# A change to a kernel

A Trainium2 kernel in raw Bass. Each change is traced through the code before it is run; then its result is given, and at the end why.

## The inputs

From the reference program:

~~~python
D_MODEL = 1024
BATCH = 1
SEQ = 512
DEPTH = 2
DEC_BATCH = 8
DEC_SEQ = 8
PAST_LEN = 512
PAGE_SIZE = 128
HEAD_DIM = 64
ML_HEADS = 4
RW_HEADS = 4
NSA_HEADS = 8
NSA_KV_HEADS = 2
NSA_GROUP = NSA_HEADS // NSA_KV_HEADS
ML_WIDTH = ML_HEADS * HEAD_DIM
RW_WIDTH = RW_HEADS * HEAD_DIM
NSA_WIDTH = NSA_HEADS * HEAD_DIM
KV_WIDTH = NSA_KV_HEADS * HEAD_DIM
MIX_WIDTH = ML_WIDTH + RW_WIDTH + NSA_WIDTH
ML_CHUNK = 64
ML_CONV = 4
ML_NORM_EPS = 1e-6
RW_LORA_W = 64
RW_LORA_A = 64
RW_LORA_G = 128
RW_GN_EPS = 64e-5
CMP_LEN = 32
CMP_STRIDE = 16
CMP_HID = 128
SEL_BLOCK = 64
SEL_TOPN = 8
WINDOW = 512
Q_BLOCK = 64
ROPE_THETA = 10000.0
D_FF = 2816
N_EXPERTS = 8
TOP_K = 2
D_EXP = 1408
RMS_EPS = 1e-6
NEG = -1e30
SEL_NEG = -1e9
FORCE_BONUS = 1e3
ML_COLS = 4 * ML_WIDTH + 2 * ML_HEADS
RW_COLS = 3 * RW_WIDTH + RW_LORA_W + RW_LORA_A + RW_LORA_G
NSA_COLS = NSA_WIDTH + 6 * KV_WIDTH + 3 * NSA_HEADS
N_IN = ML_COLS + RW_COLS + NSA_COLS
~~~

The reference program's inputs, by name, type and shape:

~~~text
x_prompt: float32 [1, 512, 1024]
x_sample: float32 [8, 8, 1024]
cache_nsa_kv: float32 [2, 40, 128, 4, 2, 64]
cache_win_kv: float32 [2, 8, 512, 2, 2, 64]
state_mlstm_C: float32 [2, 8, 4, 64, 64]
state_mlstm_n: float32 [2, 8, 4, 64]
state_mlstm_m: float32 [2, 8, 4]
state_mlstm_conv: float32 [2, 8, 3, 512]
state_rwkv_S: float32 [2, 8, 4, 64, 64]
state_rwkv_shift: float32 [2, 8, 1024]
page_table: int32 [8, 4]
norm_mix_w: float32 [2, 1024]
w_in: float32 [2, 1024, 3360]
ml_conv_w: float32 [2, 4, 512]
ml_conv_b: float32 [2, 512]
ml_b_i: float32 [2, 4]
ml_b_f: float32 [2, 4]
ml_norm_w: float32 [2, 256]
rw_mu: float32 [2, 1024]
rw_w0: float32 [2, 256]
rw_w2: float32 [2, 64, 256]
rw_a0: float32 [2, 256]
rw_a2: float32 [2, 64, 256]
rw_g2: float32 [2, 128, 256]
rw_k_k: float32 [2, 256]
rw_k_a: float32 [2, 256]
rw_r_k: float32 [2, 4, 64]
rw_ln_w: float32 [2, 256]
rw_ln_b: float32 [2, 256]
nsa_cmp_pos: float32 [2, 2, 32, 64]
nsa_cmp_w1: float32 [2, 2, 2048, 128]
nsa_cmp_w2: float32 [2, 2, 128, 64]
w_out: float32 [2, 1024, 1024]
norm_ffn_w: float32 [2, 1024]
ffn_w1: float32 [1, 1024, 2816]
ffn_w3: float32 [1, 1024, 2816]
ffn_w2: float32 [1, 2816, 1024]
moe_router: float32 [1, 1024, 8]
moe_w1: float32 [1, 8, 1024, 1408]
moe_w3: float32 [1, 8, 1024, 1408]
moe_w2: float32 [1, 8, 1408, 1024]
norm_final_w: float32 [1024]
~~~

## The kernel

This version passes the check below. Parts that the changes do not touch are left out, as marked.

~~~python
from contextlib import ExitStack
import numpy as np
import concourse.bass as bass
from concourse import mybir
F32 = mybir.dt.float32
F32R = mybir.dt.float32r
I32 = mybir.dt.int32
BF16 = mybir.dt.bfloat16
ALU = mybir.AluOpType
ACT = mybir.ActivationFunctionType
AX = mybir.AxisListType
P = 128
D = 1024
KD = D // P
SEQ = 512
# ... lines 16 to 21 left out
TILES = [(i * P, P) for i in range(PT)] + [(SEQ, NS_TOK)]
# ... lines 23 to 25 left out
HD = 64
CMP = 31
# ... lines 28 to 37 left out
RING = 11
# ... lines 39 to 44 left out
CNQ, CCK, CCV, CSK, CSV, CWK, CWV, CGATE = 16, 20, 21, 22, 23, 24, 25, 26
# ... lines 46 to 125 left out
def table_layout():
    at, col = {}, 0
    for k, v in tables().items():
        at[k] = (col, v.shape[0], v.shape[1])
# ... lines 130 to 146 left out
        self.buf, self.at, self.end = buf, start, end
    def take(self, *dims):
        n = int(np.prod(dims))
        assert self.at + n <= self.end, (self.at, n, self.end)
        v = self.buf[:, self.at:self.at + n]
        self.at += n
        if len(dims) == 2:
            v = v.rearrange("p (a b) -> p a b", b=dims[1])
        elif len(dims) == 3:
            v = v.rearrange("p (a b c) -> p a b c", b=dims[1], c=dims[2])
        elif len(dims) == 4:
            v = v.rearrange("p (a b c d) -> p a b c d", b=dims[1], c=dims[2], d=dims[3])
        return v
def build(nc, A):
    with ExitStack() as ctx:
# ... lines 162 to 172 left out
        def S(name):
            if name not in sems:
                part = name.startswith(FIRST)
                if name.startswith("moe_") and FFN_ONLY:
                    sems[name] = S(FFN_ONLY.pop())
                    return sems[name]
                if part or name.startswith(SECOND):
                    if used[part] == len(shared):
                        shared.append(ctx.enter_context(nc.semaphore(f"part_{len(shared)}")))
                    sems[name] = shared[used[part]]
                    used[part] += 1
                else:
                    sems[name] = ctx.enter_context(nc.semaphore(name))
            return sems[name]
# ... lines 187 to 195 left out
        def put_at(name, n_, at, dt=F32, rows=P):
            return nc.alloc_sbuf_tensor_at(name, [rows, n_], dt, offset=4 * at)
# ... lines 198 to 206 left out
        ident_h = put_at("ident_h", P, half_at, BF16)
        tri_h = put_at("tri_h", P, half_at + 64, BF16)
        head_h = put_at("head_h", 16, half_at + 128, BF16)
        stat_h = put_at("stat_h", 4 * 48, half_at + 136, BF16)
# ... lines 211 to 220 left out
        ps_buf = ctx.enter_context(nc.psum_tensor("ps_buf", [P, 8, 512], F32))
# ... lines 222 to 241 left out
        def tb(name, rows=None, lo=0):
            c, r, w = TAB[name]
            return tab[lo:(rows or r), c:c + w]
        ident = tb("ident")
        x = x_buf[:, :].rearrange("p (k t) -> p k t", t=T)
        hmix = n_buf[:, :].rearrange("p (k t) -> p k t", t=T)
# ... lines 248 to 251 left out
        cols = cols_buf[:, :].rearrange("p (k t) -> p k t", t=T)
# ... lines 253 to 258 left out
        n64 = sm.take(40)
# ... lines 260 to 266 left out
        gates = sm.take(5, 24)
# ... lines 268 to 280 left out
        assert sm.at <= 1400
        def V(name, k=0, lo=0, hi=P):
            c = VEC[name] + k
            return vec[lo:hi, c:c + 1]
        def bank(i, n=512, rows=P):
            return ps_buf[0:rows, i, 0:n]
# ... lines 287 to 299 left out
        RWPAD_AT = sp1.at - 8 * (1 + SEQ + NB * 9)
        R = cols_buf[:, CNQ * T:(CNQ + 8) * T].rearrange("p (k t) -> p k t", t=T)
        RU = cols[0:4, CGATE, :]
        RI = cols[32:36, CGATE, :]
        rows_sp = Space(arena, sp1.at, XL_AT)
# ... lines 305 to 312 left out
        pads = Space(arena, RWPAD_AT, sp1.at)
        rg = pads.take(2, T)
        rcumx = pads.take(2, T)
        RW_AT_ARENA = pads.at
# ... lines 317 to 324 left out
        GT = sp2.take(5, P)
# ... lines 326 to 355 left out
        def kr(j, i, which, n, lo=0, hi=P):
            o = 2 * TILES[i][0] + which * n
            return KR[lo:hi, j, o:o + n]
# ... lines 359 to 365 left out
        cvbd = sp4.take(2, 4 * HD)
# ... lines 367 to 371 left out
        after_cmp = Space(arena, sp4.at, ARENA)
        rtmp = sp4.take(T)
        rtmp2 = sp4.take(2 * P)
        sp5 = Space(arena, 0, 9 * 1024 + 256 + 4096 + 4 * 9 * CMP)
        lo_c = Space(cols_buf, 4 * T, CNQ * T)
        skq = [sp5.take(4, 512), lo_c.take(4, 512)]
        wkq = [sp5.take(4, 512), lo_c.take(4, 512)]
# ... lines 379 to 385 stand in the diff
        Cb = sp5b.take(4, 32)
        PTc = sp5b.take(4, P)
# ... lines 388 to 404 stand in the diff
        zero_buf = cols_buf[:, 2 * FC * T + 2 * T:2 * FC * T + 2 * T + D]
        htmp = Space(cols_buf, 2 * FC * T, NCH * T).take(2, T)
        def raw(slot, nk):
            return arena[:, slot * UNIT:slot * UNIT + nk * P]
        def part(slot, which, nk, size=UNIT):
            a = (2 * slot + which) * size
            return whl_buf[:, a:a + nk * P]
        def split_hi(a, slot, src, nk, size, *sig):
            a(nc.scalar.copy(part(slot, 0, nk, size), src), *sig)
# ... lines 414 to 420 left out
        def wide(b, w, m, start=True, stop=True, rows=P):
            for a_ in range(2):
                last = nc.tensor.matmul(ps_buf[0:rows, b + a_, 0:HALF], w, m[:, a_ * HALF:(a_ + 1) * HALF],
                                        start=start, stop=stop)
            return last
        def unit_products(slot, nk, size, xh, xl, b, before=None):
# ... lines 427 to 440 left out
        def norm_act(a, tag, rs, final=False):
# ... lines 442 to 453 left out
            if not final:
                for k in range(KD):
                    ac.wait_ge(S(tag + "_scaled"), k + 1)
                    a(ac.copy(XH[:, k, :], ntmp[:, k % 3, :]), S(tag + "_hi"))
# ... lines 458 to 463 left out
        def norm_dve(v, tag, rs, w, final=False):
# ... lines 465 to 471 left out
            v(ve.reciprocal(rs, rs))
            for k in range(KD + 1):
                if k < KD:
                    dst = hmix[:, k, :] if final else ntmp[:, k % 3, :]
# ... lines 476 to 517 left out
        def proj_act(a):
            for p_ in range(NCH):
# ... lines 520 to 526 left out
                if c >= CNQ + 8 and c < CGATE:
                    nc.scalar.wait_ge(S("rw_ready"), 1)
                if c < 4 or 8 <= c < 16:
                    pad, k, h = (qkpad, c, 3) if c < 4 else (rwpad, c - 8, 1)
                    a(nc.scalar.copy(pad[:, k, h:h + HALF], bank(b, HALF)))
                    a(nc.scalar.copy(pad[:, k, h + HALF:h + SEQ], bank(b + 1, rest)))
                    a(nc.scalar.copy(pad_s(pad, k, h, h), s64), S("proj_out"))
                elif c == CGATE:
                    a(nc.scalar.activation(halves(cols[:, c, :]), two(b), ACT.Identity, bias=V("gb")), S("proj_out"))
                elif CNQ <= c < CNQ + 4:
                    a(nc.scalar.mul(halves(cols[:, c, :]), two(b), SCALE), S("proj_out"))
                else:
                    a(nc.scalar.copy(halves(cols[:, c, :]), two(b)), S("proj_out"))
# ... lines 540 to 604 left out
        def onehot(h, n):
            return ident[0:4, h:h + 1].to_broadcast([4, n])
        def pairsel(j, lo=0):
            return tb(f"pair{j}", lo + 4, lo)
# ... lines 609 to 615 left out
        def rows_first_dve(v):
            ve = nc.vector
            ve.wait_ge(S("proj_out"), 1)
            v(ve.tensor_copy(r(RF), cols[32:36, CGATE, :]))
# ... lines 620 to 744 left out
        def ml_act(a):
            ac = nc.scalar
            for i, (t0, n) in enumerate(TILES):
                ac.wait_ge(S("ml_logd"), i + 1)
                ac.wait_ge(S("ml_spread_out"), 1)
                for h in range(4):
                    idx = (h % 2) * 2 + h // 2
                    a(ac.activation(DT[0:n, idx * n:idx * n + n], ps_buf[0:n, 0, h * n:h * n + n], ACT.Exp,
                                    bias=GT[0:n, i, h:h + 1]))
# ... lines 754 to 959 left out
        def rw_pe():
            pe = nc.tensor
            rounds = [0, 0]
            for group in RW_GROUPS:
                for s_, i in enumerate(group):
                    t0, n = TILES[i]
# ... lines 966 to 970 left out
                    for b, m, sig in ((0, nbt, "rw_prods"), (2, kht, "rw_prods2")):
                        for h in range(4):
                            j, f = h // 2, h % 2
                            lo, hi = 64 * f, 64 * f + 64
# ... lines 975 to 1039 left out
        def rw_tile_pe(i, s_):
            pe = nc.tensor
            t0, n = TILES[i]
# ... lines 1043 to 1107 left out
        def rw_act(a):
            for i, (t0, n) in enumerate(TILES):
                nc.scalar.wait_ge(S("rw_y"), i + 1)
                a(nc.scalar.copy(HB[0:n, 1, i, :].rearrange("p (j c) -> p j c", j=2), ps_buf[0:n, 4:6, 0:P]), S("rw_tile"))
        def rw_dve(v):
# ... lines 1113 to 1115 left out
            for group in RW_GROUPS:
                n, L = TILES[group[0]][1], levels(group[0])
                mask = tb("rwp" if n == P else "rws", n)[:, 0:2 * n].unsqueeze(1).to_broadcast([n, 2, 2 * n])
                def lev(k):
                    return tb("lev", n)[:, P * k:P * k + n].unsqueeze(1).to_broadcast([n, 4, n])
# ... lines 1121 to 1126 left out
                for s_, i in enumerate(group):
# ... lines 1128 to 1130 left out
                    v(ve.tensor_tensor(q4(Dt[s_]), q4(Dt[s_]), ident[0:n, 0:n].unsqueeze(1).to_broadcast([n, 4, n]), ALU.add),
# ... lines 1132 to 1165 left out
        def rw_tile_dve(v, i):
            ve = nc.vector
            t0, n = TILES[i]
            def spread(dst, j, which, sig):
                v(ve.tensor_tensor(dst, kr(j, 4, which, 64).unsqueeze(1).to_broadcast([P, NB, 64]),
# ... lines 1171 to 1193 left out
            if i == 4:
                for j in range(2):
                    if j:
                        ve.wait_ge(S("rw_add"), 1)
                    for m, src in ((umask, XU[0:64, 1, P * j:P * j + P]), (vmask, TK[0:64, 4, 512 + P * j:512 + P * j + P])):
                        v(ve.tensor_tensor(m[0:64], src.unsqueeze(1).to_broadcast([64, NB, P]),
                                           tb("segsb", 64).unsqueeze(2).to_broadcast([64, NB, P]), ALU.mult))
# ... lines 1201 to 1205 left out
                for j in range(2):
# ... lines 1207 to 1209 left out
                    v(ve.tensor_tensor(S0s[:, j], S0s[:, j], prod[:, j, 4:12].unsqueeze(2).to_broadcast([P, NB, P]), ALU.mult))
                ve.sem_inc(S("rw_final"), 1)
        def head_norm_step(v, m, k):
            ve = nc.vector
            hb = h_buf[:, 1280 * m:1280 * m + 1280].rearrange("p (g d) -> p g d", d=HD)
            mean, var = n64[:, 20 * m:20 * m + 20], n64b[:, 20 * m:20 * m + 20]
            if k == 1:
                v(ve.tensor_reduce(mean, hb, AX.X, ALU.add))
                v(ve.tensor_scalar(mean, mean, 1.0 / HD, None, ALU.mult))
            if k == 2:
                v(ve.tensor_tensor(hb, hb, mean.unsqueeze(2).to_broadcast([P, 20, HD]), ALU.subtract))
            if k == 3:
                v(ve.tensor_tensor(hsq, hb, hb, ALU.mult))
            if k == 4:
                v(ve.tensor_reduce(var, hsq, AX.X, ALU.add))
                v(ve.tensor_scalar(var, var, 1.0 / HD, 64e-5 if m else 1e-6, ALU.mult, ALU.add), S("hn_var"))
            if k == 6:
                ve.wait_ge(S("hn_root"), m + 1)
                v(ve.reciprocal(var, var))
                v(ve.tensor_tensor(hb, hb, var.unsqueeze(2).to_broadcast([P, 20, HD]), ALU.mult), S("hn_done"))
        def hn_dve(v, m):
            ve = nc.vector
            for j in range(2):
                ve.wait_ge(S("hn_T"), 2 * (1 - m) + j + 1)
                for a0, b0 in ((0, SEQ), (SEQ, T)):
                    b = bank(2 * j + (a0 > 0), b0 - a0)
                    o = hmix[:, 2 * m + j, a0:b0]
                    if m == 0:
                        v(ve.scalar_tensor_tensor(o, b, V("mlw", j), cols[:, CO + j, a0:b0], ALU.mult, ALU.mult))
                    else:
                        v(ve.tensor_scalar(o, b, V("lnw", j), V("lnb", j), ALU.mult, ALU.add))
                        v(ve.tensor_tensor(o, o, rcumx[:, j, a0:b0], ALU.add))
                        v(ve.tensor_tensor(o, o, rg[:, j, a0:b0], ALU.mult))
# ... lines 1243 to 1247 left out
        def hn_pe(m):
# ... lines 1249 to 1251 left out
            for j in range(2):
                for i, (t0, n) in enumerate(TILES):
                    o = ps_buf[:, 2 * j, t0:t0 + n] if i < 4 else ps_buf[:, 2 * j + 1, 0:n]
                    last = pe.transpose(o, HB[0:n, m, i, P * j:P * j + P], ident[0:n, 0:n])
                last.then_inc(S("hn_T"), 1)
        ROPED = [(CNQ, 0), (CNQ + 1, 1), (CNQ + 2, 2), (CNQ + 3, 3), (CSK, None), (CWK, None)]
        def cmp_pe():
            pe = nc.tensor
            def rope_pe(r_):
                if r_ >= 2:
                    pe.wait_ge(S("rope_out"), r_ - 1)
                wide(4 + 2 * (r_ % 2), tb("rot"), cols[:, ROPED[r_][0], :]).then_inc(S("rope_rot"), 1)
# ... lines 1264 to 1272 left out
            for w, c in enumerate((CSV, CWV)):
                for i, (t0, n) in enumerate(TILES):
                    o = ps_buf[0:n, 4 + 2 * w, i * P:i * P + P] if i < 4 else ps_buf[0:n, 5 + 2 * w, 0:P]
                    last = pe.transpose(o, cols[:, c, t0:t0 + n], ident)
# ... lines 1277 to 1279 left out
            for q in range(2):
                last = pe.matmul(ps_buf[:, 5, 256 + 24 * q:280 + 24 * q], rtmp2[64:88, P * q:P * q + P], ident[64:88, 64:88],
# ... lines 1282 to 1295 left out
        def cmp_act(a):
            ac = nc.scalar
            a(ac.activation(cols[64:88, CGATE, :], cols[64:88, CGATE, :], ACT.Sigmoid))
            for i in range(4):
                a(ac.copy(rtmp2[64:88, 0:256].rearrange("p (b i t) -> p b i t", i=4, t=TS)[:, :, i, :],
                          cols[64:88, CGATE, SEQ:T].rearrange("p (b t) -> p b t", t=TS)), S("at_gspread"))
            for u in (2, 3):
# ... lines 1303 to 1310 stand in the diff
                for i in range(4):
                    s_ = cols[:, CNQ + i, SEQ:T] if src is None else qrot[:, i, SEQ:T]
                    dst = qrs[:, w, :].rearrange("p (b i t) -> p b i t", i=4, t=TS)[:, :, i, :]
                    a(ac.copy(dst, s_.rearrange("p (b t) -> p b t", t=TS)))
            for u in range(2):
                ac.wait_ge(S("cmp_sum"), u + 1)
                a(ac.activation(hid[:, u, :], hid[:, u, :], ACT.Silu, bias=posb[:, u:u + 1]), S("cmp_silu"))
        def cmp_dve(v):
            ve = nc.vector
            for r_, (c, q) in enumerate(ROPED):
                ve.wait_ge(S("rope_rot"), r_ + 1)
                b = 4 + 2 * (r_ % 2)
                dst = cols[:, c, :] if q is None else qrot[:, q, :]
                v(ve.tensor_tensor(halves(rtmp), two(b), halves(tb("sin")), ALU.mult))
# ... lines 1325 to 1331 stand in the diff
                v(ve.tensor_tensor(sg24, ps_buf[:, 5, 256 + 24 * q:280 + 24 * q], tb("rowi"), ALU.mult))
                v(ve.tensor_reduce(sgate[:, q, :, :], sg24.rearrange("p (g i k) -> p g k i", g=2, i=4), AX.X, ALU.add),
                  *([S("at_rows_out")] if q else []))
            for u in range(2):
                ve.wait_ge(S("cmp_hid"), u + 1)
                hidden_sum_dve(v, u, S("cmp_sum"))
            ve.wait_ge(S("cmp_kv"), 1)
            for g in range(2):
                v(ve.tensor_copy(ckT[64 * g:64 * g + 64, 0:9 * CMP], ps_buf[64 * g:64 * g + 64, g, 0:9 * CMP]))
                v(ve.tensor_copy(cvt[0:CMP, :, g, :], ps_buf[0:CMP, 2 + g, :].rearrange("p (s d) -> p s d", s=8)))
                for h in range(4):
# ... lines 1343 to 1364 stand in the diff
                              start=True, stop=False)
                for g in range(2):
                    last = pe.matmul(ps_buf[:, b + g, n - P:n], ident_h[:, :], tri_h[:, :], start=False, stop=True)
                last.then_inc(S("at_scores"), 1)
            def chunk(u, c, b, at, first=False):
                w, h = HEADS[u]
                n = SEQ - P * c
                for g in range(2):
                    lo = 64 * g
# ... lines 1374 to 1384 stand in the diff
            def score_set(u, m):
                k = 3 * u + m
                b = set_banks(k)
                w, h = HEADS[u]
                if k >= 2:
                    pe.wait_ge(S("at_exp"), k - 1)
                if m == 0:
                    last = chunk(u, 0, b, 0, u == 0)
                elif m == 1:
# ... lines 1394 to 1418 stand in the diff
                    for g in range(2):
                        lo = 64 * g
                        last = pe.matmul(ps_buf[:, 4 + g, P * i + 32 * h:P * i + 32 * h + 32],
                                         cols[lo:lo + 64, CNQ + h, P * i:P * i + P],
                                         ckT[lo:lo + 64, 8 * CMP:9 * CMP + 1], start=True, stop=True)
            last.then_inc(S("at_c_scores"), 1)
            for s_ in range(len(PAIRS)):
                pair_scores(s_)
                if s_ == C_TURN:
                    pe.wait_ge(S("at_c_p"), 1)
                    for g in range(2):
                        for i in range(PT):
# ... lines 1431 to 1464 stand in the diff
            for u in range(len(HEADS)):
                for m in range(3):
                    b = set_banks(3 * u + m)
# ... lines 1468 to 1490 stand in the diff
                return Pc[:, g].rearrange("p (i h) k -> p i h k", i=4)
            v(ve.memset(mrow_h[:, :], 0.0), S("at_clear"))
            ve.wait_ge(S("at_c_scores"), 1)
            for g in range(2):
                v(ve.tensor_tensor(c_view(g), bank(4 + g).rearrange("p (i h k) -> p i h k", i=4, h=4), c_rows("cma"), ALU.add))
            v(ve.tensor_reduce(ctop, Pc, AX.X, ALU.max))
            v(ve.tensor_tensor(Pc, Pc, ctop.unsqueeze(3).to_broadcast([P, 2, 16, 32]), ALU.subtract), S("at_c_max"))
# ... lines 1498 to 1502 left out
            v(ve.tensor_reduce(ctot, Pc, AX.X, ALU.add))
            v(ve.tensor_scalar(ctot, ctot, 1e-30, None, ALU.max))
            v(ve.reciprocal(ctot, ctot))
            for g in range(2):
                v(ve.tensor_tensor(ctot[:, g].rearrange("p (i h) -> p i h", i=4),
                                   ctot[:, g].rearrange("p (i h) -> p i h", i=4), gates[:, 0:4, 12 * g:12 * g + 12:3], ALU.mult))
# ... lines 1509 to 1533 stand in the diff
        def sa_pe():
            pe = nc.tensor
            def scores(u):
                br, q, g = SU[u]
                lo = 64 * g
                kq, kc = (skq, CSK) if br == 1 else (wkq, CWK)
# ... lines 1540 to 1547 left out
                for b in range(4):
                    pe.matmul(ps_buf[32 * b:32 * b + 32, k, 0:512], qrs[lo:lo + 64, 1, 128 * q + 32 * b:128 * q + 32 * b + 32],
                              kq[q][lo:lo + 64, b, :], start=True, stop=True)
                pe.matmul(bank(k + 1, 64), qrs[lo:lo + 64, 1, 128 * q:128 * q + 128], cols[lo:lo + 64, kc, SEQ:T],
                          start=True, stop=True).then_inc(S("sa_scores"), 1)
            def turn(u):
# ... lines 1554 to 1556 left out
                for c in range(4):
                    pe.transpose(ps_buf[:, 4, P * c:P * c + P], Sb[:, u % 3, P * c:P * c + P], ident)
                pe.transpose(ps_buf[0:64, 5, 0:P], Sb[:, u % 3, SEQ:T], ident).then_inc(S("sa_T"), 1)
            def weigh(u):
                br, q, g = SU[u]
                lo = 64 * g
                vq, vt = (svq, svt) if br == 1 else (wvq, wvt)
                pe.wait_ge(S("sa_PT"), u + 1)
                if u >= 2:
                    pe.wait_ge(S("sa_acc"), u - 1)
                for c in range(4):
                    for b in range(4):
                        pe.matmul(ps_buf[32 * b:32 * b + 32, 6 + u % 2, 0:64], PTb[:, u % 3, c, 32 * b:32 * b + 32],
                                  vq[q][:, b, c, lo:lo + 64], start=c == 0, stop=False)
                for b in range(4):
                    last = pe.matmul(ps_buf[32 * b:32 * b + 32, 6 + u % 2, 0:64], PTb[0:64, u % 3, 4, 32 * b:32 * b + 32],
                                     vt[0:64, lo:lo + 64], start=False, stop=True)
                last.then_inc(S("sa_pv"), 1)
            for g, q in CU:
                lo = 64 * g
                for b in range(4):
                    last = pe.matmul(ps_buf[32 * b:32 * b + 32, 6 + g, 32 * q:32 * q + CMP],
                                     qrs[lo:lo + 64, 0, 128 * q + 32 * b:128 * q + 32 * b + 32],
                                     ckT[lo:lo + 64, CMP * (4 * q + b):CMP * (4 * q + b) + CMP], start=True, stop=True)
# ... lines 1581 to 1583 left out
            for m in range(4):
                last = pe.transpose(ps_buf[0:CMP, 6, P * m:P * m + P], Cb[:, m, 0:CMP], ident)
# ... lines 1586 to 1598 left out
            for s_ in range(2, NSU + 2):
# ... lines 1600 to 1605 left out
                weigh(s_ - 2)
            pe.wait_ge(S("sa_acc"), NSU)
            for q in range(2):
                last = pe.transpose(ps_buf[:, 6, P * q:P * q + P], osamp[:, q, :], ident)
            last.then_inc(S("sa_oT"), 1)
        def sa_act(a):
            ac = nc.scalar
            def turned(u):
# ... lines 1614 to 1616 left out
                a(ac.copy(PTb[:, u % 3, 0:4, :], bank(4).rearrange("p (c t) -> p c t", t=P)))
                a(ac.copy(PTb[0:64, u % 3, 4, :], ps_buf[0:64, 5, 0:P]), S("sa_PT"))
            def exponentials(u):
                ac.wait_ge(S("sa_max"), u + 1)
                a(ac.activation(Sb[:, u % 3, :], Sb[:, u % 3, :], ACT.Exp, bias=stat[:, u % 4, 1:2],
                                accum_out=stat[:, u % 4, 2:3]), S("sa_exp"))
            ac.wait_ge(S("sa_c_max"), 1)
            a(ac.activation(Cb[:, :, 0:CMP], Cb[:, :, 0:CMP], ACT.Exp), S("sa_c_exp"))
            exponentials(0)
            ac.wait_ge(S("sa_c_T"), 1)
            a(ac.copy(PTc[0:CMP, :, :], ps_buf[0:CMP, 6, :].rearrange("p (m t) -> p m t", m=4)), S("sa_c_PT"))
# ... lines 1628 to 1631 left out
        def sa_dve(v):
            ve = nc.vector
            def masked(u):
# ... lines 1635 to 1639 left out
                if br == 1:
                    v(ve.tensor_tensor(w[:, 0:512].rearrange("p (s k) -> p s k", s=8),
                                       bank(k).rearrange("p (s k) -> p s k", s=8),
                                       kbias[:, 2 * g + q, :].unsqueeze(2).to_broadcast([P, 8, HD]), ALU.add))
                else:
                    v(ve.tensor_copy(w[:, 0:512], bank(k)))
                    v(ve.tensor_tensor(w[:, 0:8], w[:, 0:8], tb("winm"), ALU.add))
                v(ve.tensor_tensor(w[:, SEQ:T], bank(k + 1, 64), tb("newm")[:, 64 * q:64 * q + 64], ALU.add))
                v(ve.tensor_reduce(stat[:, u % 4, 1:2], w, AX.X, ALU.max, negate=True), S("sa_max"))
            def add(u):
# ... lines 1650 to 1652 left out
                v(ve.reciprocal(st[:, 3:4], st[:, 2:3]))
# ... lines 1654 to 1656 left out
                v(ve.scalar_tensor_tensor(o, bank(6 + u % 2, 64), st[:, 3:4], o, ALU.mult, ALU.add), S("sa_acc"))
            def rows4(w, n):
                return w.unsqueeze(2).to_broadcast([P, 4, n])
            rank = tb("rank")[:, 0:6].unsqueeze(1).to_broadcast([P, 4, 6])
# ... lines 1661 to 1663 left out
            for g in range(2):
                v(ve.tensor_reduce(cmax[:, 2 * g:2 * g + 2], raw_c[g], AX.X, ALU.max))
            for g in range(2):
                v(ve.tensor_tensor(Cb[:, 2 * g:2 * g + 2, 0:CMP], raw_c[g],
                                   cmax[:, 2 * g:2 * g + 2].unsqueeze(2).to_broadcast([P, 2, CMP]), ALU.subtract),
# ... lines 1669 to 1671 left out
            v(ve.tensor_reduce(csum, Cb[:, :, 0:CMP], AX.X, ALU.add))
            v(ve.reciprocal(csum, csum))
# ... lines 1674 to 1677 left out
            for g in range(2):
                v(ve.tensor_tensor(osamp[:, :, 64 * g:64 * g + 64],
                                   ps_buf[:, 7, 128 * g:128 * g + 128].rearrange("p (q d) -> p q d", q=2),
                                   sgate[:, :, g, 0].unsqueeze(2).to_broadcast([P, 2, HD]), ALU.mult))
            ve.wait_ge(S("sa_c_same"), 1)
            v(ve.tensor_copy(imps, ps_buf[:, 6, 64:100].rearrange("p (m k) -> p m k", m=4)), S("sa_c_done"))
            v(ve.tensor_reduce(ifew, imps[:, :, 1:7], AX.X, ALU.min))
            v(ve.tensor_tensor(iw, imps[:, :, 1:7], rows4(ifew, 6), ALU.is_equal))
            v(ve.tensor_tensor(iw, iw, rank, ALU.mult))
            v(ve.tensor_reduce(ifew, iw, AX.X, ALU.max))
# ... lines 1688 to 1694 left out
            for q in range(2):
                for h in range(4):
                    v(ve.tensor_copy(hmix[:, 4 + h, SEQ + 32 * q:SEQ + 32 * q + 32].rearrange("p (b t) -> p b t", t=TS),
# ... lines 1698 to 1706 left out
        def wo_act(a, turned=False):
            for k in range(KD):
                if k >= 2:
                    nc.scalar.wait_ge(S("wo_x"), k - 1)
                a(nc.scalar.copy(split_v[:, k % 2, :], hmix[:, k, :]), S("wo_x_hi"))
# ... lines 1712 to 1735 left out
        def wo_dve(v, sets=3):
            ve = nc.vector
            for k in range(KD):
                ve.wait_ge(S("wo_x_hi"), k + 1)
                v(ve.tensor_tensor(XL[:, k, :], hmix[:, k, :], split_v[:, k % 2, :].bitcast(F32), ALU.subtract))
# ... lines 1741 to 1937 left out
        def high_part(n):
            at = 2048 * (n % 2)
            return high_bufs[n // 2 % 2][:, at:at + unit_cols(n % BLOCK_UNITS)]
        def low_part(n):
            at = 2048 * (n % RING)
# ... lines 1943 to 2048 left out
        def moe_act():
            ac = nc.scalar
            def silu(b, g):
# ... lines 2052 to 2055 left out
                ac.activation(SE[:, gi % 2, 0:n], bank(2 * (gi % 2), n), ACT.Silu).then_inc(S("moe_silu"), 1)
            def turned(b, g):
                gi = 3 * b + g
                ac.wait_ge(S("moe_hT"), gi + 1)
                ac.copy(HTH[:, 4 * g:4 * g + FG[g] // P, :],
                        bank(4 + gi % 2, FG[g]).rearrange("p (f t) -> p f t", t=P)).then_inc(S("moe_ht"), 1)
            def high(n):
                if n < BLOCK_UNITS * NBK:
# ... lines 2064 to 2067 left out
                    ac.copy(high_part(n), ring[:, 2048 * slot:2048 * slot + unit_cols(n % BLOCK_UNITS)])\
# ... lines 2069 to 2073 left out
            for b in range(NBK):
# ... lines 2075 to 2089 left out
                ac.copy(YB[:, b % 2, :].rearrange("p (h c) -> p h c", h=2), ps_buf[:, 6:8, 0:512]).then_inc(S("moe_y"), 1)
                ac.wait_ge(S("moe_y"), b + 1)
                ac.dma_start(A["ys"][P * b:P * b + P], YB[:, b % 2, :]).then_inc(S(f"moe_ys_{b % 2}"), 16)
        def moe_dve(v):
            ve = nc.vector
            nffn = vec[:, VEC["nffn"]:VEC["nffn"] + KD]
            def xbt(b):
# ... lines 2097 to 2099 left out
                v(ve.tensor_tensor(XBT, src, nffn.unsqueeze(2).to_broadcast([P, KD, P]), ALU.mult))
                v(ve.tensor_copy(XBH[:, b % 2], XBT))
                v(ve.tensor_tensor(XBL[:, b % 2], XBT, XBH[:, b % 2].bitcast(F32), ALU.subtract), S("moe_xbt"))
            def low(n):
                if n < BLOCK_UNITS * NBK:
                    ve.wait_ge(S("moe_hi"), n + 1)
                    at = 2048 * (n % RING)
                    ve.tensor_tensor(low_part(n), ring[:, at:at + unit_cols(n % BLOCK_UNITS)], high_part(n).bitcast(F32),
# ... lines 2108 to 2111 left out
            def turned_low(b, g):
                gi = 3 * b + g
                ve.wait_ge(S("moe_ht"), gi + 1)
                f = slice(4 * g, 4 * g + FG[g] // P)
                ve.tensor_tensor(HTL[:, f, :], bank(4 + gi % 2, FG[g]).rearrange("p (f t) -> p f t", t=P),
                                 HTH[:, f, :].bitcast(F32), ALU.subtract).then_inc(S("moe_htl"), 1)
            def gated(b, g):
# ... lines 2119 to 2122 left out
                ve.tensor_tensor(HE[:, gi % 2, 0:n], SE[:, gi % 2, 0:n], bank(2 * (gi % 2) + 1, n), ALU.mult)\
# ... lines 2124 to 2142 left out
        def fin_dve(v):
            ve = nc.vector
            ve.wait_ge(S("moe_wfin"), 16)
            for i in range(5):
# ... lines 2147 to 2154 left out
                v(ve.reciprocal(frs[0:n, i:i + 1], frs[0:n, i:i + 1]))
                v(ve.scalar_tensor_tensor(XT[0:n, i, :], XT[0:n, i, :], frs[0:n, i:i + 1], WFIN[0:n, :], ALU.mult, ALU.mult),
                  S("moe_fin"))
        def fin_act(a):
            ac = nc.scalar
            for i in range(5):
                n = tok(i)
                ac.wait_ge(S("moe_added"), i + 1)
                a(ac.activation(sq_buf[0:n, 0:D], XT[0:n, i, :], ACT.Square, accum_out=fsum[0:n, i:i + 1]), S("moe_fsum"))
# ... lines 2164 to 2230 left out
        def clear(tag):
# ... lines 2232 to 2235 left out
            else:
                own = {s.num for n, s in sems.items() if not n.startswith(("g_", "layer_", "half_"))}
# ... lines 2238 to 2258 left out
        with nc.Block() as block:
            @block.vector
            def _(eng):
# ... lines 2262 to 2266 left out
                eng.wait_ge(S("g_in"), 48)
                g0 = Chain(eng, S("g_chain_dve"))
                g0(nc.vector.memset(gates, 0.0))
                g0(nc.vector.tensor_copy(mlp_h[:, :], tb("mlp")))
                g0(nc.vector.tensor_copy(mls_h[:, :], tb("mls")[:, 0:NS_TOK]))
                g0(nc.vector.tensor_copy(ident_h[:, :], ident))
                g0(nc.vector.tensor_copy(tri_h[:, :], tb("tri")))
# ... lines 2274 to 2279 stand in the diff
                        v = Chain(eng, S("dve_chain"))
                        eng.wait_ge(S("small_in"), 48)
                        norm_dve(v, "mix_norm", rstd, lambda k: V("nmix", k))
                    proj_dve(v, l)
                    meet(eng, "dve")
                    ml_dve(v)
# ... lines 2286 to 2398 left out
            def _(eng):
# ... lines 2400 to 2469 left out
                for i, (t0, n) in enumerate(TILES):
                    eng.wait_ge(S("moe_fin"), i + 1)
                    eng.dma_start(A["o_y"][t0:t0 + n], XT[0:n, i, :]).then_inc(S("g_y"), 16)
# ... lines 2473 to 2489 left out
def pack(inp):
# ... lines 2491 to 2493 left out
    at, w = table_layout()
# ... lines 2495 to 2503 left out
    cols = np.array(in_columns())
# ... lines 2505 to 2624 left out
~~~

## The check

Each version is built for the chip and then run in the instruction-level simulator with its race detector on. The run must end, and the outputs must be finite and agree with the reference within bounds. A version can fail by a data race, a semaphore race, a deadlock, NaN or inf, wrong values, a read of memory that it has not written, or a refusal by the build. The simulator fills memory that was never written with NaN and refuses most reads of bytes that still belong to an earlier tile. The race detector takes semaphore waits and drains, with what follows from them, as order. Queue order serves between TensorE's matmuls and transposes, except in the row-tile case below; on another engine it does not order a compute instruction's write after an earlier compute instruction's read, whatever the distance. It also counts as data races, when nothing orders them, two engines on one PSUM bank and 32-partition quadrant, reads included; two matmuls from different row tiles of one tiling mode into one bank and quadrant; and two Pool instructions in which different Q7 cores both read or both write the same 16 partitions, the cores being counted from each operand's start partition. A wait on an engine's compute instruction covers its earlier compute instructions. Most reads of SBUF or PSUM bytes last written under another tensor's name are refused, padding included.

## Change 1, to the kernel above

~~~diff
--- before.py
+++ after.py
@@ -379,7 +379,7 @@
         svq = [sp5.take(4, PAGES, P), lo_c.take(4, PAGES, P)]
         wvq = [sp5.take(4, 4, P), after_cmp.take(4, 4, P)]
         PTs = sp5.take(2, 2, 1280)
-        gsb = sp5.take(2, 512)
+        sp5.take(1024)
         sp5b = Space(arena, 4 * 2048, 9 * 1024 + 256 + 4096 + 4 * 9 * CMP)
         Sb = sp5b.take(3, T)
         PTb = sp5b.take(3, 5, P)
@@ -388,17 +388,19 @@
         phase1 = Space(arena, 4 * 2048, 4 * 2048 + 2 * 2 * 1280)
         Pc = phase1.take(2, 16, 32)
         PcT = phase1.take(2, SEQ)
-        scaled = lo_c.take(512)
+        phase1.take(512)
+        unused = phase1.take(SEQ)
+        lo_c.take(512)
         early = Space(cols_buf, lo_c.at - 512, lo_c.at)
         negmax = early.take(4, 16)
         maxrest = early.take(4, 16)
         ctop = early.take(2, 16)
         ctot = early.take(2, 16)
+        weight = early.take(4, 16)
         mrow_h = put_at("mrow_h", SEQ, place["cols"] + lo_c.at, BF16)
         lo_c.take(256)
         late_h = Space(h_buf, 0, 2560)
-        vaug = late_h.take(2, 4, 4 * HD)
-        coef = late_h.take(512)
+        vrow = late_h.take(2, 4, P)
         qrot = Space(cols_buf, 0, 4 * T).take(4, T)
         sp6 = Space(arena, 9 * UNIT, XL_AT)
         sg = sp6.take(2, T)
@@ -1303,8 +1305,7 @@
                 a(ac.activation(hid[:, u, :], hid[:, u, :], ACT.Silu, bias=posb[:, u:u + 1]), S("cmp_silu"))
             ac.wait_ge(S("at_vrows"), 1)
             for w, dst in enumerate((svt, wvt)):
-                a(ac.copy(vaug[:, w].rearrange("p i (b d) -> p i b d", d=HD)[:, :, 0::3, :],
-                          bank(4 + 2 * w).rearrange("p (i g d) -> p i g d", i=4, g=2)))
+                a(ac.copy(vrow[:, w].rearrange("p i c -> p (i c)"), bank(4 + 2 * w)))
                 a(ac.copy(dst[0:64, :], ps_buf[0:64, 5 + 2 * w, 0:P]))
             ac.sem_inc(S("at_vrows_out"), 1)
             for w, src in ((0, None), (1, qrot)):
@@ -1325,7 +1326,6 @@
                 v(ve.tensor_tensor(dst, cols[:, c, :], tb("cos"), ALU.mult))
                 v(ve.tensor_tensor(dst, dst, rtmp, ALU.add), S("rope_out"))
             v(ve.memset(cvbd, 0.0))
-            v(ve.memset(vaug.rearrange("p w i (b d) -> p (w i) b d", d=HD)[:, :, 1:3, :], 1.0))
             v(ve.memset(ckT[:, 9 * CMP:], 0.0))
             ve.wait_ge(S("at_gates"), 1)
             for q in range(2):
@@ -1343,22 +1343,22 @@
                     r_ = slice(32 * h, 32 * h + CMP)
                     v(ve.tensor_copy(cvbd[r_, g, 64 * h:64 * h + 64], ps_buf[r_, 4 + g, 0:64]))
         PAIRS = [(i, w, h) for i in range(PT) for w in range(2) for h in range(4)]
-        HEADS = [(w, h) for w in range(2) for h in range(4)]
+        HEADS = [(w, h) for h in range(4) for w in range(2)]
         CHUNK_AT = (0, 512, 1024, 896)
-        C_TURN, C_WEIGH = 8, 16
+        C_TURN = 10
         def keys(w):
             return CSK if w == 0 else CWK
         def set_banks(k):
             return 2 * ((k + 1) % 2)
-        def out_banks(u):
-            return 4 + 2 * (u % 2)
+        def pair_banks(s_):
+            return (0, 2, 6)[s_ % 3]
         def at_pe():
             pe = nc.tensor
             def pair_scores(s_):
                 i, w, h = PAIRS[s_]
-                t0, n, b = P * i, P * (i + 1), 2 * (s_ % 2)
-                if s_ >= 2:
-                    pe.wait_ge(S("at_max"), s_ - 1)
+                t0, n, b = P * i, P * (i + 1), pair_banks(s_)
+                if s_ >= 3:
+                    pe.wait_ge(S("at_total"), s_ - 2)
                 for g in range(2):
                     lo = 64 * g
                     pe.matmul(bank(b + g, n), qrot[lo:lo + 64, h, t0:t0 + P], cols[lo:lo + 64, keys(w), 0:n],
@@ -1374,11 +1374,11 @@
                     pe.matmul(ps_buf[:, b + g, at:at + n], cols[lo:lo + 64, keys(w), P * c:P * c + P],
                               qrot[lo:lo + 64, h, P * c:SEQ], start=True, stop=False)
                 if first:
-                    pe.wait_ge(S("at_mrows"), 1)
+                    pe.wait_ge(S("at_mrows"), 2)
                 for g in range(2):
-                    j = 8 * w + 2 * h + g
-                    pe.matmul(ps_buf[:, b + g, at:at + n], head_h[:, j:j + 1].to_broadcast([P, P]),
-                              mrow_h[:, P * c:SEQ], start=False, stop=False)
+                    j, lo = 8 * w + 2 * h + g, 64 * g
+                    pe.matmul(ps_buf[:, b + g, at:at + n], head_h[lo:lo + 64, j:j + 1].to_broadcast([64, P]),
+                              mrow_h[lo:lo + 64, P * c:SEQ], start=False, stop=False)
                 for g in range(2):
                     last = pe.matmul(ps_buf[:, b + g, at:at + P], tri_h[:, :], ident_h[:, :], start=False, stop=True)
                 return last
@@ -1394,25 +1394,18 @@
                     chunk(u, 1, b, 0)
                     last = chunk(u, 3, b, 384)
                 else:
-                    chunk(u, 2, b, 0)
-                    a0 = 64 + 3 * h + w + 1
-                    for a_ in range(2):
-                        for g in range(2):
-                            last = pe.matmul(ps_buf[64 * g:64 * g + 64, b + a_, 256:512],
-                                             ident[64:88, a0 + 12 * g:a0 + 12 * g + 1].to_broadcast([24, HD]),
-                                             cols[64:88, CGATE, 256 * a_:256 * a_ + 256], start=True, stop=True)
+                    last = chunk(u, 2, b, 0)
                 last.then_inc(S("at_set"), 1)
-            def weigh(u, g):
+            def weigh(u, m):
                 w, h = HEADS[u]
-                if g == 0:
-                    pe.wait_ge(S("at_exp"), 3 * u + 3)
-                    if u >= 2:
-                        pe.wait_ge(S("at_acc"), u - 1)
-                for c in range(4):
+                pe.wait_ge(S("at_exp"), 3 * u + m + 1)
+                for c in ((0,), (1, 3), (2,))[m]:
                     n = SEQ - P * c
-                    last = pe.matmul(ps_buf[:, out_banks(u) + g, P * c:SEQ], vaug[:, w, c, P * g:P * g + P],
-                                     PTs[:, u % 2, g, CHUNK_AT[c]:CHUNK_AT[c] + n], start=c == 0, stop=c == 3)
-                if g:
+                    for g in range(2):
+                        lo = 64 * g
+                        last = pe.matmul(ps_buf[lo:lo + 64, 4 + h, P * c:SEQ], vrow[:, w, c, lo:lo + 64],
+                                         PTs[:, u % 2, g, CHUNK_AT[c]:CHUNK_AT[c] + n], start=False, stop=w == 1 and c == 2)
+                if m == 2:
                     last.then_inc(S("at_pv"), 1)
             for i in range(PT):
                 for h in range(4):
@@ -1431,34 +1424,43 @@
                             last = pe.transpose(ps_buf[:, 4 + g, P * i:P * i + P],
                                                 Pc[:, g, 4 * i:4 * i + 4, :].rearrange("p h k -> p (h k)"), ident)
                     last.then_inc(S("at_c_T"), 1)
-                if s_ == C_WEIGH:
-                    pe.wait_ge(S("at_c_PT"), 1)
-                    for h in range(4):
-                        for g in range(2):
-                            last = pe.matmul(ps_buf[64 * g:64 * g + 64, 4 + h, 0:SEQ], cvbd[:, g, 64 * h:64 * h + 64],
-                                             PcT[:, g, :], start=True, stop=True)
-                    last.then_inc(S("at_c_pv"), 1)
+            pe.wait_ge(S("at_c_PT"), 1)
+            pe.wait_ge(S("at_total"), len(PAIRS))
+            for h in range(4):
+                for g in range(2):
+                    pe.matmul(ps_buf[64 * g:64 * g + 64, 4 + h, 0:SEQ], cvbd[:, g, 64 * h:64 * h + 64],
+                              PcT[:, g, :], start=True, stop=False)
             pe.wait_ge(S("at_stat"), 1)
             for i in range(PT):
-                last = pe.matmul(ps_buf[0:48, 0, P * i:P * i + P], stat_h[:, 48 * i:48 * i + 48], ident_h[:, :],
-                                 start=True, stop=True)
+                for g in range(2):
+                    last = pe.matmul(ps_buf[64 * g:64 * g + 48, g, P * i:P * i + P], stat_h[:, 48 * i:48 * i + 48],
+                                     ident_h[:, :], start=True, stop=True)
             last.then_inc(S("at_rows"), 1)
-            pe.wait_ge(S("at_max"), len(PAIRS))
-            pe.wait_ge(S("at_c_out"), 1)
             for u in range(len(HEADS) + 1):
                 for m in range(3):
                     if u < len(HEADS):
                         score_set(u, m)
-                    if u and m < 2:
+                    if u:
                         weigh(u - 1, m)
         def at_act(a):
             ac = nc.scalar
+            def total(s_):
+                i, w, h = PAIRS[s_]
+                n, b = P * (i + 1), pair_banks(s_)
+                ac.wait_ge(S("at_max"), s_ + 1)
+                for g in range(2):
+                    j = 8 * w + 2 * h + g
+                    a(ac.activation(unused[:, 0:n], ps_buf[:, b + g, 0:n], ACT.Exp, bias=negmax[:, i, j:j + 1],
+                                    accum_out=weight[:, i, j:j + 1]), *([S("at_total")] if g else []))
             ac.wait_ge(S("at_c_max"), 1)
             a(ac.activation(Pc, Pc, ACT.Exp), S("at_c_exp"))
-            ac.wait_ge(S("at_c_T"), 1)
-            a(ac.copy(PcT, ps_buf[:, 4:6, 0:SEQ]), S("at_c_PT"))
-            ac.wait_ge(S("at_c_pv"), 1)
-            a(ac.copy(hmix[:, 4:8, 0:SEQ], ps_buf[:, 4:8, 0:SEQ]), S("at_c_out"))
+            for s_ in range(len(PAIRS)):
+                total(s_)
+                if s_ == C_TURN:
+                    ac.wait_ge(S("at_c_T"), 1)
+                    a(ac.copy(PcT, ps_buf[:, 4:6, 0:SEQ]), S("at_c_PT"))
+            ac.wait_ge(S("at_weight"), 1)
+            a(ac.activation(weight, weight, ACT.Ln), S("at_ln"))
             ac.wait_ge(S("at_clear"), 1)
             ac.wait_ge(S("at_rows"), 1)
             a(ac.copy(mrow_h[0:48, :], ps_buf[0:48, 0, 0:SEQ]), S("at_mrows"))
@@ -1468,23 +1470,16 @@
                     ac.wait_ge(S("at_set"), 3 * u + m + 1)
                     if u >= 2 and m == 0:
                         ac.wait_ge(S("at_pv"), u - 1)
-                    if m < 2:
-                        ac.activation(PTs[:, u % 2, :, 512 * m:512 * m + 512], ps_buf[:, b:b + 2, 0:512], ACT.Exp)\
-                            .then_inc(S("at_exp"), 1)
-                    else:
-                        if u >= 2:
-                            ac.wait_ge(S("at_acc"), u - 1)
-                        ac.copy(gsb[:, u % 2, :].rearrange("p (a t) -> p a t", a=2), ps_buf[:, b:b + 2, 256:512])\
-                            .then_inc(S("at_gate"), 1)
-                        a(ac.activation(PTs[:, u % 2, :, 1024:1280], ps_buf[:, b:b + 2, 0:256], ACT.Exp), S("at_exp"))
+                    at, n = 512 * m, 256 if m == 2 else 512
+                    a(ac.activation(PTs[:, u % 2, :, at:at + n], ps_buf[:, b:b + 2, 0:n], ACT.Exp), S("at_exp"))
         def at_dve(v):
             ve = nc.vector
             def top(s_):
                 i, w, h = PAIRS[s_]
-                b = 2 * (s_ % 2)
+                b = pair_banks(s_)
                 ve.wait_ge(S("at_scores"), s_ + 1)
-                ve.tensor_reduce(negmax[:, i, 8 * w + 2 * h:8 * w + 2 * h + 2], ps_buf[:, b:b + 2, 0:P * (i + 1)], AX.X,
-                                 ALU.max, negate=True).then_inc(S("at_max"), 1)
+                v(ve.tensor_reduce(negmax[:, i, 8 * w + 2 * h:8 * w + 2 * h + 2], ps_buf[:, b:b + 2, 0:P * (i + 1)], AX.X,
+                                   ALU.max, negate=True), S("at_max"))
             def c_rows(name):
                 return tb(name).rearrange("p (i k) -> p i k", i=4).unsqueeze(2).to_broadcast([P, 4, 4, 32])
             def c_view(g):
@@ -1509,25 +1504,25 @@
             v(ve.tensor_tensor(Pc, Pc, ctot.unsqueeze(3).to_broadcast([P, 2, 16, 32]), ALU.mult), S("at_c_p"))
             for s_ in range(4, len(PAIRS)):
                 top(s_)
-            ve.wait_ge(S("at_max"), len(PAIRS))
+            ve.wait_ge(S("at_total"), len(PAIRS))
+            v(ve.reciprocal(weight, weight))
+            branch = gates[:, 0:4, :].rearrange("p i (g h k) -> p i h g k", g=2, h=4)
+            for w in range(2):
+                half_ = weight[:, :, 8 * w:8 * w + 8].rearrange("p i (h g) -> p i h g", g=2)
+                v(ve.tensor_tensor(half_, half_, branch[:, :, :, :, 1 + w], ALU.mult))
+            v(ve.tensor_scalar(weight, weight, 1e-37, None, ALU.max), S("at_weight"))
+            ve.wait_ge(S("at_ln"), 1)
+            v(ve.tensor_tensor(negmax, negmax, weight, ALU.add))
             sh = stat_h[:, :].rearrange("p (i k) -> p i k", i=4)
             v(ve.tensor_copy(sh[:, :, 0:16], negmax))
             v(ve.tensor_tensor(maxrest, negmax, sh[:, :, 0:16], ALU.subtract))
             v(ve.tensor_copy(sh[:, :, 16:32], maxrest))
             v(ve.tensor_tensor(sh[:, :, 32:48], maxrest, sh[:, :, 16:32], ALU.subtract), S("at_stat"))
-            for u in range(len(HEADS)):
-                w, h = HEADS[u]
-                b = out_banks(u)
-                ve.wait_ge(S("at_pv"), u + 1)
-                ve.reciprocal(coef[0:64], ps_buf[64:128, b, :]).then_inc(S("at_recip"), 1)
-                ve.reciprocal(coef[64:128], ps_buf[0:64, b + 1, :]).then_inc(S("at_recip"), 1)
-                ve.wait_ge(S("at_gate"), u + 1)
-                ve.wait_ge(S("at_recip"), 2 * u + 2)
-                v(ve.tensor_tensor(coef, coef, gsb[:, u % 2, :], ALU.mult))
-                for g in range(2):
-                    r_ = slice(64 * g, 64 * g + 64)
-                    v(ve.tensor_tensor(scaled[r_], ps_buf[r_, b + g, :], coef[r_], ALU.mult), *([S("at_acc")] if g else []))
-                v(ve.tensor_tensor(hmix[:, 4 + h, 0:SEQ], hmix[:, 4 + h, 0:SEQ], scaled, ALU.add))
+            ve.wait_ge(S("at_rows"), 1)
+            v(ve.tensor_copy(mrow_h[64:112, :], ps_buf[64:112, 1, 0:SEQ]), S("at_mrows"))
+            for h in range(4):
+                ve.wait_ge(S("at_pv"), 2 * h + 2)
+                v(ve.tensor_copy(hmix[:, 4 + h, 0:SEQ], ps_buf[:, 4 + h, :]))
         CU = [(g, q) for g in range(2) for q in range(2)]
         SU = [(br, q, g) for br in (2, 1) for q in range(2) for g in range(2)]
         NSU = len(SU)
@@ -2274,6 +2269,8 @@
                 g0(nc.vector.memset(head_h[:, :], 0.0))
                 g0(nc.vector.tensor_tensor(n64[0:48, 0:16], tb("ident", 48)[:, 0:16], tb("ident", 48)[:, 16:32], ALU.add))
                 g0(nc.vector.tensor_tensor(head_h[0:48, :], n64[0:48, 0:16], tb("ident", 48)[:, 32:48], ALU.add))
+                g0(nc.vector.tensor_tensor(n64[64:112, 0:16], ident[64:112, 64:80], ident[64:112, 80:96], ALU.add))
+                g0(nc.vector.tensor_tensor(head_h[64:112, :], n64[64:112, 0:16], ident[64:112, 96:112], ALU.add))
                 for l in range(DEPTH):
                     meets["dve"] = 0
                     if l:
~~~

### Trace

1. Hunks in order.
 - Layout: `gsb` becomes a bare `sp5.take(1024)`. `phase1` gains a 512 gap and `unused`. `scaled` becomes a bare take, and `weight` joins `early`. `vaug`/`coef` become `vrow`.
 - cmp_act/cmp_dve: one full-bank copy into `vrow` per branch, and the ones memset goes.
 - Constants: `HEADS` is head-major, `C_TURN` is 10, and `pair_banks` gives 0, 2, 6.
 - at_pe: pairs wait on `at_total`; the row add is K=64; gate matmuls go; `weigh` accumulates into bank 4+h over the compressed product; the statistics are transposed twice.
 - at_act: `total`, a Ln, and uniform exponentials.
 - at_dve: weights folded into `negmax`, second half of `mrow_h`, final copies.
 - Setup: `head_h` rows 64:112.

2. Layout. `sp5` takes 4 × 2048 = 8192, PTs 5120 (to 13312), then 1024 (to 14336). Its end is 9216+256+4096+1116 = 14684. `phase1` takes 1024+1024+512+512 = 3072 of 5120. `early` takes 64+64+32+32+64 = 256 of 512. `vrow` takes 1024 of 2560. The later offsets of `lo_c` do not move. All of it fits.

3. Does `unused` or Pc/PcT collide with PTs, which starts at the same 8192? ACT writes PTs only after `at_set` reaches 1. PE issues that increment after the `cvbd` matmuls that read PcT, and PE matmuls complete in order. DVE finished Pc at `at_c_p`, which PE waited on. `unused` is touched by ACT alone, through chained `a(...)` calls. It is never read. No conflict there.

4. Pair pipeline. Pair 0 uses banks 0,1; pair 1 uses 2,3; pair 2 uses 6,7; pair 3 uses 0,1 and waits `at_total` ≥ 1, which is the `total` of pair 0. Pair 31 waits for 29, which is pair 28, with the same 31%3 = 28%3 = 1. `total(s_)` waits `at_max` ≥ s_+1, so ACT's read of a bank follows DVE's. PE's rewrite follows ACT's.

5. Are banks 6,7 free at pair 2, which is now earlier than their old first use at s_=16? Their last cmp readers are DVE's rope multiply and ACT's `bank(4 + 2 * w)`, `ps_buf[0:64, 5 + 2 * w, 0:P]`. ACT runs the Silu pair after these. The compressed keys need both Silu results, and the c-scores read `ckT` made from them. A PE wait on `cmp_silu` covers ACT's earlier reads. The exact wait lines are left out, but the data dependency demands them.

6. Deadlock between DVE, ACT and PE? ACT begins with `at_c_max`, which DVE emits after `at_c_scores`, and PE issues those before any pair. The printed DVE code has no `top` before `at_c_max`. Tops 0 to 3 therefore sit in the left-out lines after it, and top(3) needs pair 3, hence total(0), hence top(0) and the c exponential. At s_=10 PE waits `at_c_p`, which needs tops 0 to 3 only, while pair 10 needs `at_total` 8, reached by tops after `at_c_p`. ACT reaches `at_c_T` after total(10), whose scores were issued before the turn. Pair 14 waits for 12, after ACT's PcT copy. PE has already sent `at_c_T`. No cycle.

7. Banks 4..7 for the compressed product. `wait_ge(S("at_total"), 32)` frees 6,7, and `at_c_PT` frees 4,5. Each matmul has start=True on 64 partitions (two quadrants), so g=0 and g=1 clear separate zero regions. The Trainium skill's PSUM page says `first_mm` clears bank × quadrants written. Nothing else starts in banks 4..7 afterwards, so start=False really adds.

8. Statistics. `weight` holds the sum of exp(score−max). DVE waits `at_total` 32, takes the reciprocal, and multiplies by gates. `branch` is (g h k) reordered to h, g, k, stepping 3 for h and 12 for g, with k=1+w. This matches the old `3 * h + w + 1` plus 12g. `half_` is 8w+2h+g split as (h g). Shapes are [P,4,4,2] on both sides. The clamp at 1e-37 keeps Ln finite. Then negmax += ln(gate/total), so exp(score+row) is the gated probability, and summing w=0 and 1 onto the compressed result is the wanted total. ACT's reads of `negmax` precede `at_ln`, on which DVE waits before changing it.

9. Row split: three bf16 parts at columns 0:16, 16:32, 32:48 keep the sum nearly fp32. The transposes give rows 0:48 in bank 0 and 64:112 in bank 1. ACT reads bank 0, DVE bank 1: no shared bank. `mrow_h` was memset whole, so rows 48:64 and 112:128 are zeros under the same name. `at_clear` orders ACT's write, and DVE's own chain orders its write.

10. `head_h` rows 64:112: for row 64+r, ident columns 64+j, 80+j, 96+j hit r=j, 16+j, 32+j, as in rows 0:48. `n64[64:112]` is written before it is read, and every SBUF operand starts at partition 64. Legal and defined.

11. `at_mrows` has two incrementers, ACT and DVE. Could one satisfy the wait? The only wait is for 2, and each gives one, so both are needed. It stands in set 0 (banks 2,3) before the K=64 adds. Set 1 writes banks 0,1 later on PE, after both reads.

12. Row tiles in `chunk`: g=0 uses rows 0:64 into bank b, g=1 rows 64:128 into bank b+1. The following `tri_h` matmul is K=128, a different mode. Pair banks 6,7 keep the same g-to-bank rule. No two row tiles of a mode meet in one bank and quadrant.

13. Weigh loop. u=0: sets 0,1,2. u=1, m=0: set 3 waits `at_exp` 2, then weigh(0,0) waits 1. m=1: chunks 1 (PTs 512:896) and 3 (896:1024), wait 2. m=2: chunk 2 (1024:1280), wait 3, then `at_pv` 1. ACT at u=2 waits `at_pv` 1 before reusing slot 0; PE's set 6 waits `at_exp` 5, already reachable. Set 8 waits 7, needing only `at_pv` 1. Last pass u=8 only weighs u=7. No cycle.

14. Values: `vrow[:, w, c, lo:lo+64]` is [128 keys, group g], since the transpose leaves channels as (g d). Output partitions lo:lo+64 of bank 4+h match hmix. stop=True stands only on the last chunk's matmul, as in the old code, and stop has no effect on the chip per the PSUM page.

15. Final copies: DVE waits `at_pv` 2h+2, i.e. u=2h+1, the head's second branch; bank 4+h gets no later weigh write. At h=0, PE is already writing bank 5, not 4. The semaphores removed are `at_c_pv`, `at_c_out`, `at_gate`, `at_recip` and `at_acc`; every printed wait on them goes too.

16. Ranking: no printed line yields a fault. The riskiest new access is the long accumulation in banks 4..7 begun over pair bank 6,7. It is closed by `pe.wait_ge(S("at_total"), len(PAIRS))` and by the start=False weighs. The remaining doubt is the left-out filling of `gates`, the cmp waits before bank 6, and precision. The forecast is a pass.

Verdict before the run: it passes the check (chance of passing: 85 in 100).

### Result

The version passed the check. It also gave the right result on a Trainium2 chip.

## Why change 1 passed

A near version failed with a data race:

~~~text
PsumBankConflict: PSUM bank conflict (core 0): DVE READ(ps_buf) and the earlier PE WRITE(ps_buf) both use PSUM bank 2, partitions 64-95, and nothing orders them: the earlier instruction is PE instruction #2320 and engine DVE is only synchronized with PE instructions through #2319.
Prior Instruction I-12648 :  PE Matmult out=[dt.float32@ps_buf_set+1024:[[4096, 128], [1, 512]]] in=[dt.float32@cols_buf_52_set:[[15552, 64], [1, 512]], dt.float32@cols_buf_52_set+12672:[[15552, 64], [1, 128]]] start_tensor_calc=True stop_tensor_calc=False tile_size=(64, 128) tile_position=(0, 0) 
[cut]
~~~

From that version to this one:

~~~diff
--- before.py
+++ after.py
@@ -1434,5 +1434,5 @@
             for i in range(PT):
                 for g in range(2):
-                    last = pe.matmul(ps_buf[64 * g:64 * g + 48, 2 * g, P * i:P * i + P], stat_h[:, 48 * i:48 * i + 48],
+                    last = pe.matmul(ps_buf[64 * g:64 * g + 48, g, P * i:P * i + P], stat_h[:, 48 * i:48 * i + 48],
                                      ident_h[:, :], start=True, stop=True)
             last.then_inc(S("at_rows"), 1)
@@ -1520,5 +1520,5 @@
             v(ve.tensor_tensor(sh[:, :, 32:48], maxrest, sh[:, :, 16:32], ALU.subtract), S("at_stat"))
             ve.wait_ge(S("at_rows"), 1)
-            v(ve.tensor_copy(mrow_h[64:112, :], ps_buf[64:112, 2, 0:SEQ]), S("at_mrows"))
+            v(ve.tensor_copy(mrow_h[64:112, :], ps_buf[64:112, 1, 0:SEQ]), S("at_mrows"))
             for h in range(4):
                 ve.wait_ge(S("at_pv"), 2 * h + 2)
~~~

The tightest place is the second statistics transpose, which DVE reads while PE goes on to the first score set. `set_banks(0)` is 2, and `chunk(0, 0, 2, 0, True)` issues its two `start=True` score matmuls into banks 2 and 3 before `pe.wait_ge(S("at_mrows"), 2)`. Nothing there waits for DVE's copy.

This version puts rows 64:112 in bank 1 (`ps_buf[64 * g:64 * g + 48, g, ...]`). Banks 0 and 1 are next written by set 1, which PE issues after the `at_mrows` wait. That wait needs both the ACT copy of bank 0 and the DVE copy of bank 1.

The near version used `2 * g`, so DVE read bank 2. The message names PE #2320 writing at `ps_buf_set+1024`, which is 2 × 512, 512 wide, from 64 rows with start true: the g = 0 matmul of that first chunk. DVE was synchronized only through #2319, likely the last statistics transpose, through `at_rows`. The reader is likely the `mrow_h[64:112, :]` copy, since its instruction is not printed.

The deciding rule is the check's: two engines on one bank and quadrant need an order. The Trainium skill's PSUM page lists such an overlap as a hardware error. The near version on a chip: not run.

The trace in hindsight. Step 11 decided it: the wait for 2 "stands in set 0 (banks 2,3)" before the row adds, and set 1 takes banks 0 and 1 "after both reads". Step 9 supplied the banks of the two readers.

Step 16 ranked the accumulation in banks 4 to 7 as riskiest, while the near run shows the tightest place is the bank choice closed in step 11.

Step 5 rested on left-out cmp waits, and step 6 placed tops 0 to 3 in left-out lines. The pass settles both for the simulator, along with the filling of `gates` and the precision of the Ln fold. The right result on the chip supports the values there.

To carry over. When a change adds a second reader of a PSUM scratch result on another engine, find the next PE write to that bank and quadrant and check that it is issued after a wait that covers both readers. Matmuls issued just before that wait are not protected by it.
